# A change to a kernel

A Trainium2 kernel in raw Bass. Each change is traced through the code before it is run; then its result is given, and at the end why.

## The inputs

From the reference program:

~~~python
D_MODEL = 1024
BATCH = 1
SEQ = 256
DEPTH = 2
N_A_LAYERS = DEPTH // 2
N_B_LAYERS = DEPTH - N_A_LAYERS
HEAD_DIM = 64
A_HEADS = D_MODEL // (2 * HEAD_DIM)
A_VDIM = 2 * HEAD_DIM
A_QK_WIDTH = A_HEADS * 2 * HEAD_DIM
A_V_WIDTH = A_HEADS * A_VDIM
B_HEADS = D_MODEL // HEAD_DIM
B_WIDTH = B_HEADS * HEAD_DIM
FFN_HIDDEN = 256 * ((8 * D_MODEL // 3 + 255) // 256)
BLOCK_Q = 128
NUM_BUCKETS = 32
MAX_DISTANCE = 128
N_MOD = 9
EPS = 1e-6
DEPTH_2 = 1
N_MEM = 256
SC_WIDTH = D_MODEL
SC_KERNEL = 3
CF_WIDTH = D_MODEL
CF_KERNEL = 31
XA_HEADS = 4
XA_HEAD_DIM = D_MODEL // XA_HEADS
PEER_HEADS = 8
PEER_NKEYS = 128
PEER_TOPK = 16
PEER_QDIM = 256
PEER_HALF = PEER_QDIM // 2
PEER_EXPERTS = PEER_NKEYS * PEER_NKEYS
PEER_CHUNK = 128
IN_COLS = 3 * SC_WIDTH + 2 * CF_WIDTH + 2 * D_MODEL
_drawn_inputs = setup_inputs
def setup_inputs(seed=0):
    out = dict(first_inputs(seed))
    for name, value in second_inputs(seed + 1).items():
        if name != "x":
            out[name + "_2"] = value
    return out
def setup_inputs(seed=0):
    import zlib
    import numpy as np
    out = dict(_drawn_inputs(seed))
    spreads = {}
    factors = {'norm_g': 3.036,
     'a_lambda': 4.542,
     'a_subln_g': 3.97,
     'kv_ada_b': 3.365,
     'kv_norm_g': 4.913,
     'cf_b_pw1_2': 4.069,
     'cf_conv_b_2': 2.688,
     'cf_ln_g_2': 3.91,
     'cf_ln_b_2': 4.441,
     'cf_b_pw2_2': 3.095,
     'norm_xa_g_2': 8.0,
     'norm_mem_g_2': 7.204,
     'final_norm_g_2': 8.036,
     'norm_peer_g_2': 8.0,
     'peer_u_2': 2.673}
    for name, (base, spread) in spreads.items():
        noise = np.random.default_rng([zlib.crc32(name.encode()), seed]).standard_normal(out[name].shape)
        drawn = base * np.exp(spread * noise) if base else spread * noise
        out[name] = __import__('jax').numpy.asarray(drawn.astype(out[name].dtype))
    for name, factor in factors.items():
        out[name] = (out[name] * factor).astype(out[name].dtype)
    return out
~~~

## The kernel

This version passes the check below. Parts that the changes do not touch are left out, as marked.

~~~python
import math
from contextlib import ExitStack
import numpy as np
import concourse.bass as bass
from concourse import mybir
F32 = mybir.dt.float32
F32R = mybir.dt.float32r
U32 = mybir.dt.uint32
ACT = mybir.ActivationFunctionType
ALU = mybir.AluOpType
AX = mybir.AxisListType
P = 128
D = 1024
DC = D // P
SEQ = 256
TT = SEQ // P
FFN = 256 * ((8 * D // 3 + 255) // 256)
FC = FFN // P
HD = 64
A_HEADS = D // (2 * HD)
B_HEADS = D // HD
NB = 32
# ... lines 23 to 27 left out
PH, NK, TK = 8, 128, 16
SLOTS_PER_TILE = PH * TK
_COLS = [("c", 8), ("ada_b", 160), ("norm_g", 48), ("kv_norm_g", 8), ("final_g", 8), ("norm_mix_g", 8),
         ("cf_b_pw1", 16), ("sc_w", SCK * 8), ("cf_w", CFK * 8), ("cf_conv_b", 8), ("ln_g", 8), ("ln_b", 8),
         ("b_pw2", 8), ("norm_xa_g", 8), ("norm_mem_g", 8), ("norm_peer_g", 8), ("subln_g", 1),
         ("fgate_w", DC * B_HEADS)]
# ... lines 34 to 37 left out
ADA_TILES = 80
DIRECT = range(5, 8)
MOD_L0, MOD_KV, MOD_L1 = 0, 72, 88
G = COL["norm_g"]
NORMS = [(G, MOD_L0), (G + 8, MOD_L0 + 24), (G + 16, MOD_L0 + 48), (COL["kv_norm_g"], MOD_KV),
         (G + 24, MOD_L1), (G + 32, MOD_L1 + 24), (G + 40, MOD_L1 + 48),
         (COL["final_g"], None), (COL["norm_mix_g"], None), (COL["norm_mem_g"], None),
# ... lines 45 to 51 stand in the diff
WO_TILE = WO_K * P
_LIN = [("f00_in", 22, TILE, "ad"), ("f00_out", 16, WO_TILE, "d"),
        ("a_q", 4, TILE, "aa"), ("a_k", 4, TILE, "dd"), ("a_v", 4, TILE, "ad"), ("a_o", 4, TILE, "dd"),
        ("f01_in", 22, TILE, "ad"), ("f01_out", 16, WO_TILE, "d"),
        ("s_k", 4, TILE, "dd"), ("s_v", 4, TILE, "ad"),
        ("f10_in", 22, TILE, "ad"), ("f10_out", 16, WO_TILE, "d"),
        ("b_q", 4, TILE, "aa"), ("b_o", 4, TILE, "dd"),
# ... lines 59 to 134 left out
        self.eng, self.sem, self.n, self.i, self.step = eng, sem, 0, None, 0
# ... lines 136 to 141 left out
        self.i, self.step, self.start = i, step, self.n
# ... lines 143 to 146 left out
def build_program(nc, a, out):
    ctx = ExitStack()
    with ctx:
        def sb(name, shape, dt=F32):
            return ctx.enter_context(nc.sbuf_tensor(name, shape, dt))
        def sem(name):
            return ctx.enter_context(nc.semaphore(name))
# ... lines 154 to 171 left out
        HH = three(place("HH", HH_AT, DC * SEQ, F32R), DC)
        HL = three(place("HL", HL_AT, DC * SEQ, F32R), DC)
        YACC = three(place("YACC", HH_AT, 2 * D), 2)
        junk = three(place("junk", HL_AT, 2 * D), 2)
        SQ = three(place("SQ", SQ_AT, DC * SEQ), DC)
        XTOK = three(place("XTOK", SQ_AT, TT * D), TT)
        KS = three(place("KS", KS_AT, DC * SEQ), DC)
        bias = KS
        EH = three(place("EH", KS_AT, DC * SEQ, F32R), DC)
        CA2 = three(place("CA2", KS_AT, PH * TK * TK), PH)
        VS = three(place("VS", VS_AT, TT * D), TT)
        EL = three(place("EL", VS_AT, DC * SEQ, F32R), DC)
        HTOK = three(place("HTOK", VS_AT, TT * D), TT)
        X = three(place("X", X_AT, DC * SEQ), DC)
# ... lines 186 to 203 left out
        table_rep = work[0:NB + 1, 4096:5120].rearrange("p (h n) -> p h n", h=A_HEADS)
        onehot = work[0:NB + 1, 5120:5632]
# ... lines 206 to 211 left out
        fgate_b = sb("fgate_b", [B_HEADS, 1])
        f_z, f_t = SQ[0:B_HEADS, 0, :], SQ[0:B_HEADS, 1, :]
        f_sum = sb("f_sum", [B_HEADS, SEQ])
        f_neg = sb("f_neg", [B_HEADS, SEQ])
        subk = sb("subk", [P, 2, NK])
# ... lines 217 to 231 left out
        silu = wk(2 * FC * SEQ, 512, 2, SEQ)
        graw = wk(2 * FC * SEQ + 512, 512, 2, SEQ)
        stg = wk(0, 4096, A_HEADS, 512)
        T = wk(12288, 2048, DC, SEQ)
        QT = wk(0, 2048, DC, SEQ)
# ... lines 237 to 239 left out
        LG = wk(8192, 1024, 2, 2, SEQ)
        EX = (wk(9216, 1024, 2, 2, SEQ), wk(12288, 1024, 2, 2, SEQ))
        PR = wk(10240, 1024, 2, 2, SEQ)
        PT = (wk(11264, 1024, 2, 512), wk(13312, 1024, 2, 512))
        DQ = wk(2048, 2048, DC, SEQ)
        DK = wk(4096, 2048, DC, SEQ)
# ... lines 246 to 251 left out
        Z = wk(6400, 2048, DC, SEQ)
        SG = wk(8448, 2048, DC, SEQ)
        CG = wk(10496, 2048, DC, SEQ)
# ... lines 255 to 257 left out
        S = (wk(0, 2048, 2 * PH, NK), wk(2048, 2048, 2 * PH, NK))
        S2 = wk(4096, 2048, 2 * PH, NK)
        CA = wk(6144, 2048, PH, TK * TK)
        NS = HALF * TK
        QP = wk(8192, 4096, 2 * PH, SEQ)
# ... lines 263 to 283 left out
        DOT = mr(256, 2)
        CF = mr(256, 2)
        GS = mr(16)
        YS = mr(4)
        assert at_mr[0] <= 2 * TILE
        ps = ctx.enter_context(nc.psum_tensor("ps", [P, 8, 512], F32))
        ps_norm = ps[:, 4, 0:SEQ]
        ps_mod = ps[:, 7, 0:8]
        ps_direct = ps[:, 6, 0:2 * len(DIRECT)]
        ps_s = (ps[:, 5:7, :], ps[:, 2:5:2, :])
        PT_BANK = (7, 3)
        ps_f = ps[0:B_HEADS, 5, 0:SEQ]
        SUB_BANK = (1, 3, 0, 2)
        bias_rows = nc.dram_tensor("bias_rows", (A_HEADS, P * 512), F32).ap()
        def col(name, k=0, n=1):
            return prm[:, COL[name] + k:COL[name] + k + n]
        def slot(ring_, g, width=None):
            lo = (g % RING) * TILE
            return ring_[:, lo:lo + (TILE_WIDTH[g] if width is None else width)]
        def first_tile(n):
            if n < 4:
                return first[:, n * TILE:(n + 1) * TILE]
# ... lines 306 to 350 left out
        units_done = sem("units_done")
        freed = {"a": sem("freed_by_scalar"), "d": sem("freed_by_vector")}
# ... lines 353 to 380 left out
        s_ready = sem("s_ready")
# ... lines 382 to 395 left out
        def _(sp):
            sp.dma_start(table[0:NB, :], a["rel_bias"]).then_inc(small_loaded, 16)
            sp.dma_start(onehot[:, :], a["onehot"]).then_inc(small_loaded, 16)
# ... lines 399 to 404 left out
            def tiles(name, t0=0, n=None, i=None):
                ln = LIN[name]
                for t in range(t0, t0 + (ln.tiles if n is None else n)):
# ... lines 408 to 410 left out
                    src = a[name][t] if i is None else a[name][bass.ds(i * BODY + t, 1)].rearrange("a p f -> (a p) f")
                    sp.dma_start(slot(raw, g), src).then_inc(w_loaded[g % RING], 16)
# ... lines 413 to 428 left out
            for odd in range(2):
                sp.dma_start(DQ[64 * odd:64 * odd + 1, :, :], f_sum[odd:B_HEADS:2, :]).then_inc(decay_loaded, 16)
                sp.dma_start(DK[64 * odd + 1:64 * odd + 2, :, :], f_neg[odd:B_HEADS:2, :]).then_inc(decay_loaded, 16)
# ... lines 432 to 447 left out
        def _(pool):
# ... lines 449 to 466 left out
            def lows(name, src):
                for k in range(DC):
                    pool.wait_ge(hh_ready, SET[name] + k + 1)
                    nc.gpsimd.tensor_tensor(HL[:, k, :], src[:, k, :], f32(HH[:, k, :]), ALU.subtract
                                            ).then_inc(hl_ready, 1)
            def second_lows(name, src):
                for k in range(DC):
                    pool.wait_ge(eh_ready, ESET[name] + k + 1)
                    nc.gpsimd.tensor_tensor(EL[:, k, :], src[:, k, :], f32(EH[:, k, :]), ALU.subtract
# ... lines 476 to 487 left out
            def hidden(n, w_in, w_out, nxt):
                def one(j, i=None):
# ... lines 490 to 495 left out
                    nc.gpsimd.tensor_tensor(lo, graw[:, j % 2, :], f32(hi), ALU.subtract).then_inc(hidden_lo, 1)
# ... lines 497 to 511 left out
            pool.wait_ge(units_done, LIN["f10_out"].unit_end)
# ... lines 513 to 533 left out
            pool.wait_ge(units_done, LIN["pq"].unit_end)
            def gather(t, part, first, pairs):
                rows = (a["peer_u"], a["peer_v"])[part]
                seg = 2 * t + part
# ... lines 538 to 551 left out
            for t in range(TT):
                for half in range(2):
                    pool.wait_ge(idx_ready, 2 * t + half + 1)
                    gather(t, 0, half * N_GROUPS // 2, N_GROUPS // 4)
                gather(t, 1, 0, N_GROUPS // 2)
        @block.tensor
        def _(pe):
            mm, turn = nc.tensor.matmul, nc.tensor.transpose
            def freed_wait(q, i):
                if i is None:
                    e, n = FREE[q - BANKS]
                    pe.wait_ge(freed[e], n)
                    return
                e, n = FREE[q - BANKS + 2 * BODY]
                pe.wait_ge(freed[e], i * BODY + (n - BODY))
            def product(out_, whole, split, k0, k1, first, last, left=False):
                for k in range(k0, k1):
                    for n, (u, v_) in enumerate(((0, 0), (0, 1), (1, 0))):
                        ops = (whole(u, k), split(v_, k))
                        ins = mm(out_, ops[1] if left else ops[0], ops[0] if left else ops[1],
                                 start=(first and k == k0 and n == 0), stop=(last and k == k1 - 1 and n == 2))
                return ins
            def tile_wait(g, i=None):
                low_wait(pe, g, i)
            def wparts(g):
                k = DC if TILE_WIDTH[g] == TILE else WO_K
                return [slot(r, g).rearrange("p (k n) -> p k n", k=k) for r in (w_hi, w_lo)]
            def feat_tile(name, t, i=None, mid=None, new=None):
# ... lines 580 to 584 left out
                src = (EH, EL) if second else (HH, HL)
                if new is not None and t == 0:
                    hi_sem, lo_sem, n0 = (eh_ready, el_ready, ESET[new]) if second else (hh_ready, hl_ready, SET[new])
                    for part in range(2):
                        for m in range(2):
                            q = ln.chunk0 + m
                            if part == 0:
                                freed_wait(q, i)
                            for k in range(DC):
# ... lines 594 to 600 stand in the diff
                    return
                for m in range(2):
                    q = ln.chunk0 + 2 * t + m
# ... lines 604 to 610 stand in the diff
                    last.then_inc(units_done, 1)
            def tok_tile(name, t, mid=None):
                ln = LIN[name]
                g = ln.tile0 + t
                tile_wait(g)
                w = wparts(g)
                for m in range(TT):
                    q = ln.chunk0 + TT * t + m
# ... lines 619 to 625 stand in the diff
                pe.wait_ge(acc_ready, at(i, 4, summed(n)))
                if n >= 1:
                    pe.wait_ge(mods_ready, at(i, 4, summed(n) - 1))
                for m in range(2):
                    last = mm(ps_mod[:, m:m + 1], mod_acc[:, n % 2, 0, m * P:(m + 1) * P], ones[:, 0:1],
                              start=True, stop=True)
                last.then_inc(modsum_ready, 1)
            def norm_sum(n, ks=range(DC)):
                for k in ks:
# ... lines 635 to 639 left out
                    last = mm(ps_norm, ones[:, :], SQ[:, k, :], start=(k == 0), stop=(k == DC - 1))
                    if k == DC - 1:
                        last.then_inc(sumsq_ready, 1)
            def ffn(f, w_in, w_out, new, nxt, ada):
                ln = LIN[w_in]
                more = ada is not None
                pe.wait_ge(freed["a"], FREE[ln.chunk0][1] - 1)
                pe.wait_ge(freed["d"], FREE[ln.chunk0 + 1][1] - 1)
# ... lines 648 to 655 left out
                for t in range(16):
                    g = lo.tile0 + t
                    tile_wait(g)
                    m, half = t // 2, t % 2
                    q = lo.chunk0 + m
                    if half == 0:
                        freed_wait(q, None)
# ... lines 663 to 669 stand in the diff
                        mod_sum(ada + 14 + m - 1)
                norm_sum(nxt)
                if more:
                    pe.wait_ge(root_ready, RANK[nxt] + 1)
                    mod_sum(ada + 19)
            def residual(name, new, nxt):
                for t in range(4):
                    feat_tile(name, t, new=new)
                norm_sum(nxt)
            def attention(kind):
# ... lines 680 to 683 left out
                def scores(s):
                    c = s - s0
                    for qt in range(TT):
# ... lines 687 to 692 left out
                        for m in range(2):
                            o = ps_s[qt][:, m, 0:nk]
                            if kind == "X":
                                for e in range(2):
                                    cc = 4 * c + 2 * m + e
                                    last = mm(o, QT[:, cc, qt * P:(qt + 1) * P], kt[:, cc, 0:nk],
                                              start=(e == 0), stop=(e == 1))
                            else:
                                r = slice(64 * m, 64 * m + 64)
                                last = mm(o, QT[r, c, qt * P:(qt + 1) * P], kt[r, c, 0:nk],
                                          start=True, stop=(kind == "A"))
                                if kind == "B":
                                    r = slice(64 * m, 64 * m + 2)
                                    last = mm(o, DQ[r, c, qt * P:(qt + 1) * P], DK[r, c, 0:nk], start=False, stop=True)
                        last.then_inc(scores_done, 1)
                def turn_probs(s):
# ... lines 709 to 711 left out
                    for m in range(1 if kind == "A" else 2):
                        bank = PT_BANK[m]
                        blocks = [(0, 0), (0, 1), (1, 1)] if kind != "X" else [(0, 0), (0, 1), (1, 0), (1, 1)]
                        for b, (k, qt) in enumerate(blocks):
                            last = turn(ps[:, bank, b * P:(b + 1) * P], PR[:, qt, m, k * P:(k + 1) * P], ident[:, :])
                    last.then_inc(turned, 1)
                def values(s):
# ... lines 719 to 722 left out
                    if kind == "X":
                        for m in range(2):
                            for e in range(2):
                                f = (2 * c + m) * hw + e * P
                                for k in range(2):
                                    last = mm(ps[:, m, e * SEQ:(e + 1) * SEQ], v[:, k, f:f + P],
                                              PT[s % 2][:, m, k * SEQ:(k + 1) * SEQ], start=(k == 0), stop=(k == 1))
                    else:
                        for m in range(1 if kind == "A" else 2):
                            f = c * P + m * hw
                            rows = slice(m * hw, m * hw + hw)
                            mm(ps[rows, 0, 0:SEQ], v[:, 0, f:f + hw], PT[s % 2][:, m, 0:SEQ], start=True, stop=False)
                            last = mm(ps[rows, 0, P:SEQ], v[:, 1, f:f + hw], PT[s % 2][:, m, SEQ:SEQ + P],
                                      start=False, stop=True)
                    last.then_inc(pv_done, 1)
# ... lines 738 to 742 left out
                    turn_probs(s)
                    if s > s0:
                        values(s - 1)
                values(s1 - 1)
            pe.wait_ge(vec_consts, 1)
            pe.wait_ge(consts_ready, 3)
            pe.wait_ge(table_ready, 1)
# ... lines 750 to 756 stand in the diff
                if n < 6:
                    pe.wait_ge(first_loaded[n], 16)
                    w = first_tile(n)
                else:
                    pe.wait_ge(mod_loaded[n % 2], 16)
                    w = mod_ring[:, (n % 2) * TILE:(n % 2 + 1) * TILE]
                w = w.rearrange("p (k n) -> p k n", k=DC)
                for m in range(2):
                    c0 = 2 * (n - DIRECT[0]) + m
                    for k in range(DC):
                        last = mm(ps_direct[:, c0:c0 + 1], w[:, k, m * P:(m + 1) * P], c_act[:, k:k + 1],
                                  start=(k == 0), stop=(k == DC - 1))
                if n == DIRECT[-1]:
                    last.then_inc(direct_ready, 1)
# ... lines 771 to 779 left out
            pe.wait_ge(freed["a"], LIN["a_v"].freed_a)
            pe.wait_ge(freed["d"], LIN["a_v"].freed_d)
            attention("A")
            pe.wait_ge(attn_ready, STEP_END["A"])
            for b in range(4):
                pe.wait_ge(sub_sq, b + 1)
                mm(ps[:, SUB_BANK[b], :], ones[:, :], SQ[:, 2 * b:2 * b + 2, :], start=True, stop=True
# ... lines 787 to 794 left out
            fw = col("fgate_w", 0, DC * B_HEADS).rearrange("p (k n) -> p k n", k=DC)
            for k in range(DC):
                for n, part in enumerate((HH, HL)):
                    last = mm(ps_f, fw[:, k, :], f32(part[:, k, :]), start=(k == 0 and n == 0),
                              stop=(k == DC - 1 and n == 1))
            last.then_inc(fz_done, 1)
# ... lines 801 to 804 left out
            pe.wait_ge(freed["a"], LIN["b_q"].freed_a)
# ... lines 806 to 816 left out
            for t in range(4):
                feat_tile("mix_b", t)
                if t == 0:
                    for k in range(DC):
                        pe.wait_ge(conv_done, k + 1)
                        last = mm(ps_norm, ones[:, :], Z[:, k, :], start=(k == 0), stop=(k == DC - 1))
                    last.then_inc(mean_sum, 1)
            for k in range(DC):
                pe.wait_ge(ln_sq, k + 1)
                last = mm(ps_norm, ones[:, :], SQ[:, k, :], start=(k == 0), stop=(k == DC - 1))
            last.then_inc(ln_sum, 1)
# ... lines 828 to 837 left out
            for t in range(4):
                feat_tile("x_q", t, new="n10")
            pe.wait_ge(freed["a"], LIN["x_q"].freed_a)
            pe.wait_ge(freed["d"], LIN["x_v"].freed_d)
            attention("X")
            pe.wait_ge(attn_ready, STEP_END["X"])
            residual("x_o", "attX", N_PEER)
            def head_scores(h):
                pe.wait_ge(freed["a"], FREE[LIN["pq"].chunk0 + 2 * h + 1][1])
                for t in range(TT):
                    if h >= 2:
                        pe.wait_ge(s_ready, 2 * (h - 2) + t + 1)
                    if h == 0 and t == 0:
                        pe.wait_ge(sub_loaded, 16)
                    for p_ in range(2):
                        last = mm(ps[:, 3 + 2 * (h % 2) + t, p_ * NK:(p_ + 1) * NK], QP[:, 2 * h + p_, t * P:(t + 1) * P],
                                  subk[:, p_, :], start=True, stop=True)
                    last.then_inc(sub_scores, 1)
            for t in range(8):
                feat_tile("pq", t, new="n11", mid=(lambda: head_scores(t - 1)) if t else None)
            head_scores(7)
            for b in range(8):
                src, t, half = (T, X)[b // 4], (b // 2) % 2, b % 2
                if b >= 2:
                    pe.wait_ge(tok_ready, b - 1)
                for c in range(4):
                    last = turn(ps[:, b % 2, c * P:(c + 1) * P], src[:, 4 * half + c, t * P:(t + 1) * P], ident[:, :])
                last.then_inc(tok_turned, 1)
        @block.scalar
        def _(act):
            step = Chain(act, act_step)
            f = nc.scalar.activation
            def split(g, i=None):
# ... lines 871 to 873 left out
                if g >= RING:
                    act.wait_ge(units_done, at(i, 2 * BODY, TILE_UNIT[g - RING]))
                f(slot(w_hi, g), slot(raw, g), ACT.Copy).then_inc(hi_ready, 1)
            def preload(func):
                f(act_scratch[:, :], eps[:, :], func)
            def load_mod(n, i=None):
                act.wait_ge(acc_ready, at(i, 4, summed(n - 2)))
                src = a["ada"][n] if i is None else a["ada"][bass.ds(i * 4 + n, 1)].rearrange("a p f -> (a p) f")
                act.dma_start(mod_ring[:, (n % 2) * TILE:(n % 2 + 1) * TILE], src).then_inc(mod_loaded[n % 2], 16)
            def square(n, k, ready=None):
                if ready is not None:
                    act.wait_ge(freed["d"], ready)
# ... lines 886 to 905 left out
            def norm_high(n, second=False):
                for k in range(DC):
                    act.wait_ge(t_ready, 8 * n + k + 1)
                    if second:
                        f(EH[:, k, :], T[:, k, :], ACT.Copy).then_inc(eh_ready, 1)
                    else:
                        f(HH[:, k, :], T[:, k, :], ACT.Copy).then_inc(hh_ready, 1)
            def take(name, q, dst, func=ACT.Copy, **kw):
# ... lines 914 to 920 stand in the diff
                def slot_(t, i=None):
                    if more and t in (1, 2, 4, 5, 19, 20):
                        k = {1: 0, 2: 1, 4: 2, 5: 3, 19: 12, 20: 13}[t]
                        load_mod(ada + k + 2, i)
# ... lines 925 to 931 stand in the diff
                    split(ln.tile0 + t + 3, i)
                split(ln.tile0 + 2)
                with act.Fori(0, 3) as i:
                    for t in range(BODY):
                        slot_(t, i)
                for t in range(18, 22):
                    slot_(t)
# ... lines 939 to 949 left out
            def exps(s):
                par = s % 2
                kind = STEPS[s][0]
                for qt in range(TT):
# ... lines 954 to 957 left out
                    for m in range(2):
                        b = 2 * qt + m
                        src, sign = (ps_s[qt][:, m, 0:nk], 1.0) if kind == "X" else (LG[:, qt, m, 0:nk], -1.0)
                        last = f(EX[par][:, qt, m, 0:nk], src, ACT.Exp, bias=nmax[:, par, b:b + 1], scale=sign,
                                 accum_out=rowsum[:, par, b:b + 1])
                    last.then_inc(exp_ready, 1)
            def attention(kind):
                s0, s1 = STEP0[kind], STEP_END[kind]
                def output(s):
                    c = s - s0
                    act.wait_ge(pv_done, s + 1)
                    if kind == "X":
                        f(OT[:, 4 * c:4 * c + 4, :].rearrange("p (a b) n -> p a (b n)", a=2), ps[:, 0:2, :],
                          ACT.Copy).then_inc(attn_ready, 1)
                    else:
                        f(OT[:, c, :], ps[:, 0, 0:SEQ], ACT.Copy).then_inc(attn_ready, 1)
                    if kind != "A" or c % 2:
                        act.wait_ge(attn_ready, s + 1)
                    if kind == "X":
                        for k in range(4 * c, 4 * c + 4):
                            f(HH[:, k, :], OT[:, k, :], ACT.Copy).then_inc(hh_ready, 1)
                    elif kind == "B":
                        f(HH[:, c, :], OT[:, c, :], ACT.Copy).then_inc(hh_ready, 1)
# ... lines 981 to 983 left out
                for s in range(s0, s1):
# ... lines 985 to 990 left out
                    for m in range(1 if kind == "A" else 2):
                        last = f(PT[s % 2][:, m, 0:n], ps[:, PT_BANK[m], 0:n], ACT.Copy)
                    last.then_inc(probsT_ready, 1)
# ... lines 994 to 998 left out
                if n < 6:
                    act.dma_start(first_tile(n), a["ada"][n]).then_inc(first_loaded[n], 16)
                else:
                    act.dma_start(mod_ring[:, (n % 2) * TILE:(n % 2 + 1) * TILE], a["ada"][n]).then_inc(mod_loaded[n % 2], 16)
            act.wait_ge(vec_consts, 1)
            f(c_act[:, :], col("c", 0, DC), ACT.Silu).then_inc(c_ready, 1)
            act.wait_ge(lam_sum_ready, 1)
# ... lines 1006 to 1012 stand in the diff
            norm_root(0)
            act.wait_ge(freed["a"], 6)
            act.wait_ge(freed["d"], 2)
            act.dma_start(bias_rows.rearrange("h (p j) -> p h j", p=P), stg).then_inc(rows_written, 16)
            split(0)
            split(1)
            act.wait_ge(direct_ready, 1)
# ... lines 1020 to 1044 left out
            for b in range(4):
                act.wait_ge(sub_sum, b + 1)
                f(T[:, 2 * b:2 * b + 2, :].rearrange("p a n -> p (a n)"), ps[:, SUB_BANK[b], :], ACT.Sqrt, scale=1.0 / P,
                  bias=eps[:, :]).then_inc(sub_root, 1)
            for c in range(DC):
                act.wait_ge(sub_done, c // 2 + 1)
                f(HH[:, c, :], OT[:, c, :], ACT.Copy).then_inc(hh_ready, 1)
# ... lines 1052 to 1065 left out
            step(f(f_z, ps_f, ACT.Identity, bias=fgate_b[:, :]))
# ... lines 1067 to 1090 left out
            for c in range(DC):
                split(LIN["mix_a"].tile0 + 2 * c + 2)
                if c >= 2:
                    act.wait_ge(freed["d"], FREE[LIN["mix_a"].chunk0 + 4 * (c - 2) + 3][1])
                take("mix_a", 4 * c, T0[:, c % 2, :])
                split(LIN["mix_a"].tile0 + 2 * c + 3)
                take("mix_a", 4 * c + 2, T1[:, c % 2, :], ACT.Sigmoid, bias=col("cf_b_pw1", 8 + c))
            for t in range(8):
                split(LIN["mix_g"].tile0 + t + 2)
                for q in (2 * t, 2 * t + 1):
                    take("mix_g", q, SG[:, q, :] if q < DC else CG[:, q - DC, :], ACT.Sigmoid)
            def short_high(k):
                act.wait_ge(freed["d"], FREE[LIN["mix_b"].chunk0 + k][1])
                f(EH[:, k, :], C3[:, k, :], ACT.Copy).then_inc(eh_ready, 1)
            preload(ACT.Sqrt)
            for t in range(4):
# ... lines 1107 to 1110 left out
                if t == 1:
                    act.wait_ge(mean_sum, 1)
                    f(ZB, ps_norm, ACT.Copy, scale=1.0 / D).then_inc(mean_ready, 1)
# ... lines 1114 to 1122 left out
            for k in range(DC):
                act.wait_ge(ln_scaled, k // 4 + 1)
                f(Z[:, k, :], Z[:, k, :], ACT.Silu, scale=col("ln_g", k), bias=col("ln_b", k)).then_inc(ln_ready, 1)
            split(LIN["sc_out"].tile0 + 3)
            act.wait_ge(ln_ready, DC)
            act.wait_ge(units_done, LIN["mix_b"].unit_end)
            for k in range(DC):
                f(HH[:, k, :], Z[:, k, :], ACT.Copy).then_inc(hh_ready, 1)
            for t in range(2, 4):
                split(LIN["sc_out"].tile0 + t + 2)
            def merged_high(k):
                act.wait_ge(freed["d"], FREE[LIN["cf_out"].chunk0 + k][1])
                f(EH[:, k, :], SG[:, k, :], ACT.Copy).then_inc(eh_ready, 1)
# ... lines 1136 to 1158 left out
                split(LIN["x_q"].tile0 + t + 2)
                for q in (2 * t, 2 * t + 1):
                    take("x_q", q, QT[:, q, :], scale=(D // 4) ** -0.5)
            attention("X")
            residual("x_o", N_PEER)
            norm_root(N_PEER)
            norm_high(N_PEER)
            def sub_copies(h):
                for t in range(TT):
                    act.wait_ge(sub_scores, 2 * h + t + 1)
                    f(S[t][:, 2 * h:2 * h + 2, :].rearrange("p a n -> p (a n)"), ps[:, 3 + 2 * (h % 2) + t, 0:2 * NK],
                      ACT.Copy).then_inc(s_ready, 1)
            for t in range(8):
                split(LIN["pq"].tile0 + t + 2)
                for q in (2 * t, 2 * t + 1):
                    take("pq", q, QP[:, q, :])
                if t:
                    sub_copies(t - 1)
            sub_copies(7)
            for b in range(8):
                dst = (HTOK, XTOK)[b // 4]
                act.wait_ge(tok_turned, b + 1)
                f(dst[:, (b // 2) % 2, (b % 2) * 512:(b % 2 + 1) * 512], ps[:, b % 2, :], ACT.Copy).then_inc(tok_ready, 1)
# ... lines 1182 to 1198 left out
        def _(dve):
# ... lines 1200 to 1206 left out
            def mod_acc_tile(n, i=None):
# ... lines 1208 to 1215 left out
                for k in range(DC):
                    acc = mod_acc[:, s, k % 2, :]
                    if k < 2:
                        ins = v.tensor_scalar(acc, w[:, k, :], c_act[:, k:k + 1], None, ALU.mult)
                    else:
                        ins = v.scalar_tensor_tensor(acc, w[:, k, :], c_act[:, k:k + 1], acc, ALU.mult, ALU.add)
# ... lines 1222 to 1224 left out
            def mod_take(n, i=None):
                dve.wait_ge(modsum_ready, at(i, 4, summed(n)))
                if i is None:
                    dst, b = mods[:, 2 * n:2 * n + 2], col("ada_b", 2 * n, 2)
                else:
                    dst = mods[:, bass.ds(i * 8 + 2 * n, 2)]
                    b = prm[:, bass.ds(i * 8 + (COL["ada_b"] + 2 * n), 2)]
                v.tensor_tensor(dst, ps_mod[:, 0:2], b, ALU.add).then_inc(mods_ready, 1)
            def norm(n, src, name=None, mods_done=None, dst=None):
                g, m0 = NORMS[n]
                dst = T if dst is None else dst
                if m0 is not None:
                    dve.wait_ge(mods_ready, summed(mods_done - 1))
                    step(v.scalar_tensor_tensor(gain[:, :], mods[:, m0 + 8:m0 + 16], 1.0, prm[:, g:g + 8],
                                                ALU.add, ALU.mult))
# ... lines 1240 to 1246 left out
                for k in range(DC):
                    gk = prm[:, g + k:g + k + 1] if m0 is None else gain[:, k:k + 1]
                    v.scalar_tensor_tensor(dst[:, k, :], src[:, k, :], gk, rinv[:, :], ALU.mult, ALU.mult
                                           ).then_inc(t_ready, 1)
                if m0 is not None:
                    for k in range(DC):
                        low(k)
            def take(name, q, op):
# ... lines 1255 to 1261 stand in the diff
                def slot_(t, i=None):
                    acc = {0: 0, 1: 1, 3: 2, 4: 3, 18: 12, 19: 13}.get(t) if more else None
                    got = {1: 0, 2: 1, 4: 2, 5: 3, 19: 12, 20: 13}.get(t) if more else None
                    if acc is not None:
                        mod_acc_tile(ada + acc, i)
                    split(ln.tile0 + t + 2, i)
                    if got is not None:
                        mod_take(ada + got, i)
                    q = ln.chunk0 + 2 * t + 1
# ... lines 1271 to 1277 stand in the diff
                        step.enter(i, 4 * DC)
                    for t in range(BODY):
                        slot_(t, i)
                    if more:
                        step.leave(3)
                for t in range(18, 22):
                    slot_(t)
                dve.wait_ge(mods_ready, summed(ada + 13 if more else ADA_TILES - 1))
                step(v.tensor_scalar(half_gate[:, :], mods[:, gate0:gate0 + 8], 0.5, None, ALU.mult))
                lo = LIN[w_out]
                for m in range(DC):
# ... lines 1289 to 1296 left out
                    take(w_out, m, lambda p: v.scalar_tensor_tensor(
                        X[:, m, :], p, half_gate[:, m:m + 1], X[:, m, :], ALU.mult, ALU.add))
                split(lo.tile0 + 2 * DC + 1)
            def residual(name, gate0=None):
                for t in range(4):
                    split(LIN[name].tile0 + t + 2)
                    for q in (2 * t, 2 * t + 1):
                        if gate0 is None:
                            take(name, q, lambda p: v.tensor_tensor(X[:, q, :], p, X[:, q, :], ALU.add))
                        else:
                            take(name, q, lambda p: v.scalar_tensor_tensor(
                                X[:, q, :], p, mods[:, gate0 + q:gate0 + q + 1], X[:, q, :], ALU.mult, ALU.add))
            def logits(s):
                kind, c = STEPS[s]
                par = s % 2
                for qt in range(TT):
# ... lines 1313 to 1322 left out
                    for m in range(2):
                        last = v.tensor_tensor_reduce(out=LG[:, qt, m, 0:nk], in0=ps_s[qt][:, m, 0:nk], in1=b,
                                                      scale=-1.0, scalar=3.0e38, op0=ALU.add, op1=ALU.min,
                                                      accum_out=nmax[:, par, 2 * qt + m:2 * qt + m + 1])
                    last.then_inc(logits_ready, 1)
            def probs(s):
# ... lines 1329 to 1333 left out
                if kind == "A":
                    step(v.tensor_tensor(r, r, lam_vec[:, :], ALU.mult))
                if s:
                    dve.wait_ge(turned, s)
                if kind == "A":
                    for qt, nk in ((0, P), (1, SEQ)):
                        step(v.tensor_scalar(PR[:, qt, 0, 0:nk], EX[par][:, qt, 0, 0:nk], r[:, 2 * qt:2 * qt + 1], None,
                                             ALU.mult), lag=1)
                    for qt, nk in ((0, P), (1, SEQ)):
                        if qt:
                            dve.wait_ge(dve_step, step.n)
                        v.scalar_tensor_tensor(PR[:, qt, 0, 0:nk], EX[par][:, qt, 1, 0:nk], r[:, 2 * qt + 1:2 * qt + 2],
                                               PR[:, qt, 0, 0:nk], ALU.mult, ALU.add).then_inc(probs_ready, 1)
                    return
                for qt in range(TT):
                    nk = SEQ if kind == "X" or qt == 1 else P
                    v.tensor_tensor(PR[:, qt, :, 0:nk], EX[par][:, qt, :, 0:nk],
                                    r[:, 2 * qt:2 * qt + 2].unsqueeze(2).broadcast_to([P, 2, nk]), ALU.mult
# ... lines 1352 to 1362 left out
            step(v.memset(lam_vec[:, :], 1.0))
            dve.sem_inc(vec_consts, 1)
            dve.wait_ge(small_loaded, 64)
            v.tensor_copy(table_rep[:, :, :], table[:, :].unsqueeze(2).broadcast_to([NB + 1, A_HEADS, P])
                          ).then_inc(table_ready, 1)
            lp = lamp[:, :].rearrange("p (a b n) -> p a b n", a=2, b=2)
            step(v.tensor_tensor(lam_prod[:, :, :], lp[:, :, 0, :], lp[:, :, 1, :], ALU.mult))
# ... lines 1370 to 1376 stand in the diff
            step(v.tensor_tensor(lam_vec[:, 1:2], lam_exp[:, 1:2], lam_exp[:, 0:1], ALU.subtract))
            step(v.tensor_scalar(lam_vec[:, 1:2], lam_vec[:, 1:2], -LAM_INIT, None, ALU.add))
            step(v.tensor_copy(lam_vec[:, 3:4], lam_vec[:, 1:2]))
            step(v.tensor_scalar(sub_gain[:, :], col("subln_g"), 1.0 - LAM_INIT, None, ALU.mult))
            for n in range(DIRECT[0]):
                mod_acc_tile(n)
                if n:
# ... lines 1384 to 1389 left out
            step(v.tensor_tensor(mods[:, n0:n0 + n_], ps_direct, col("ada_b", n0, n_), ALU.add))
# ... lines 1391 to 1412 left out
            for b in range(4):
# ... lines 1414 to 1417 left out
                v.scalar_tensor_tensor(oq, oq, sub_gain[:, :], tq, ALU.mult, ALU.mult).then_inc(sub_done, 1)
# ... lines 1419 to 1435 left out
            step(v.tensor_tensor_scan(f_sum[:, :], f_t[:, :], f_z[:, :], 0.0, ALU.mult, ALU.add))
            v.tensor_scalar(f_neg[:, :], f_sum[:, :], -1.0, None, ALU.mult).then_inc(f_ready, 1)
# ... lines 1438 to 1450 left out
            norm(N_FINAL, X, dst=X)
# ... lines 1452 to 1455 left out
            def taps(c, k0, k1):
                for k in range(k0, k1):
                    dst = (Z, SQ)[k % 2]
                    step(v.scalar_tensor_tensor(dst[:, c, :], CV[:, c, k:k + SEQ], col("cf_w", 8 * k + c), dst[:, c, :],
                                                ALU.mult, ALU.add), lag=1)
            for c in range(DC):
                split(LIN["mix_a"].tile0 + 2 * c + 2)
                dve.wait_ge(freed["a"], FREE[mix + 4 * c][1])
                take("mix_a", 4 * c + 1, lambda p: v.tensor_tensor(U[:, c, SCK - 1:], p, T0[:, c % 2, :], ALU.mult))
                split(LIN["mix_a"].tile0 + 2 * c + 3)
                dve.wait_ge(freed["a"], FREE[mix + 4 * c + 2][1])
                take("mix_a", 4 * c + 3, lambda p: v.scalar_tensor_tensor(
                    CV[:, c, CFK - 1:], p, col("cf_b_pw1", c), T1[:, c % 2, :], ALU.add, ALU.mult))
                dve.wait_ge(freed["d"], FREE[mix + 4 * c + 3][1])
                w31 = lambda k: col("cf_w", 8 * k + c)
                step(v.tensor_scalar(Z[:, c, :], CV[:, c, 0:SEQ], w31(0), col("cf_conv_b", c), ALU.mult, ALU.add), lag=1)
                step(v.tensor_scalar(SQ[:, c, :], CV[:, c, 1:1 + SEQ], w31(1), None, ALU.mult), lag=1)
                taps(c, 2, EARLY_TAPS)
            for c in range(DC):
                w3 = lambda k: col("sc_w", 8 * k + c)
                step(v.tensor_scalar(C3[:, c, :], U[:, c, 0:SEQ], w3(0), None, ALU.mult), lag=1)
                taps(c, EARLY_TAPS, CFK)
                step(v.scalar_tensor_tensor(C3[:, c, :], U[:, c, 1:1 + SEQ], w3(1), C3[:, c, :], ALU.mult, ALU.add), lag=1)
                v.tensor_tensor(Z[:, c, :], Z[:, c, :], SQ[:, c, :], ALU.add).then_inc(conv_done, 1)
                dve.wait_ge(conv_done, c + 1)
                step(v.scalar_tensor_tensor(C3[:, c, :], U[:, c, 2:2 + SEQ], w3(2), C3[:, c, :], ALU.mult, ALU.add), lag=1)
            dve.wait_ge(dve_step, step.n)
            for t in range(4):
                split(LIN["mix_b"].tile0 + t + 2)
                for q in (2 * t, 2 * t + 1):
                    take("mix_b", q, lambda p: v.tensor_tensor(C3[:, q, :], p, C3[:, q, :], ALU.mult))
                if t == 1:
                    dve.wait_ge(mean_ready, 1)
                    for half in (slice(0, 4), slice(4, 8)):
                        v.tensor_tensor(Z[:, half, :], Z[:, half, :], ZB.unsqueeze(1).broadcast_to([P, 4, SEQ]),
# ... lines 1491 to 1493 left out
            for half in (slice(0, 4), slice(4, 8)):
                v.tensor_tensor(Z[:, half, :], Z[:, half, :], rinv[:, :].unsqueeze(1).broadcast_to([P, 4, SEQ]),
                                ALU.mult).then_inc(ln_scaled, 1)
            dve.wait_ge(freed["a"], LIN["mix_g"].freed_a)
            for t in range(4):
                split(LIN["sc_out"].tile0 + t + 2)
                for q in (2 * t, 2 * t + 1):
                    take("sc_out", q, lambda p: v.tensor_tensor(SG[:, q, :], p, SG[:, q, :], ALU.mult))
            for t in range(4):
                split(LIN["cf_out"].tile0 + t + 2)
# ... lines 1504 to 1510 stand in the diff
            residual("mix_out")
            for t in range(4):
                split(LIN["x_k"].tile0 + t + 2)
                if t == 0:
                    dve.wait_ge(hl_ready, SET["n9"] + DC)
                    norm(N_XA, X)
                for q in (2 * t, 2 * t + 1):
# ... lines 1518 to 1526 left out
            def head_best(t, h):
                dve.wait_ge(s_ready, 2 * h + t + 1)
                hps = (2 * h, 2 * h + 1)
                s_ = S[t]
# ... lines 1531 to 1548 left out
            def choose(t, half):
                hs = slice(half * HALF, (half + 1) * HALF)
                hp2 = slice(2 * half * HALF, 2 * (half + 1) * HALF)
                n_ = HALF * TK
                cs = slice(half * n_, (half + 1) * n_)
# ... lines 1554 to 1562 left out
                for src, side, dst, room in ((AF, 0, I0, S[t]), (BF, 1, I1, S2)):
                    eq = room[:, hp2, :].rearrange("p a n -> p (a n)").rearrange("p (c j) -> p c j", c=n_)
                    step(v.tensor_tensor(eq, src[:, cs].unsqueeze(2).broadcast_to([P, n_, TK]),
                                         iota16[:, :].unsqueeze(1).broadcast_to([P, n_, TK]), ALU.is_equal))
                    e4 = eq.rearrange("p (h k) j -> p h k j", h=HALF)
                    step(v.tensor_tensor(e4, e4, tif[:, :, side, :].unsqueeze(2).broadcast_to([P, HALF, TK, TK]), ALU.mult))
                    step(v.reduce_sum(dst[:, cs], eq, axis=AX.X))
                v.scalar_tensor_tensor(IDX[:, t, cs], I0[:, cs], float(NK), I1[:, cs], ALU.mult, ALU.add
                                       ).then_inc(idx_ready, 1)
            def gates(t):
# ... lines 1573 to 1576 left out
                step(v.tensor_tensor(gt, gt, GS[:, 8:16].unsqueeze(2).broadcast_to([P, PH, TK]), ALU.mult))
# ... lines 1578 to 1584 left out
            def dot(t, group, j, dst, i=None):
                dve.wait_ge(row_loaded[j], at(i, 16, 16 * (group + 1)))
                v.tensor_tensor_reduce(out=junk[:, j % 2, :], in0=rows_ring[:, j * D:(j + 1) * D], in1=HTOK[:, t, :],
                                       scale=1.0, scalar=0.0, op0=ALU.mult, op1=ALU.add, accum_out=dst
# ... lines 1589 to 1591 left out
            def weighted(t, first, n):
                seg = (2 * t + 1) * N_GROUPS + first
                with dve.Fori(0, n) as i:
# ... lines 1595 to 1597 left out
                    for j in range(GROUP):
                        dve.wait_ge(row_loaded[j], i * 16 + 16 * (seg + 1))
                        y = YACC[:, j % 2, :]
                        v.scalar_tensor_tensor(y, rows_ring[:, j * D:(j + 1) * D], coef16[:, j:j + 1], y,
                                               ALU.mult, ALU.add).then_inc(rows_free, 1)
# ... lines 1603 to 1614 left out
            for t in range(TT):
# ... lines 1616 to 1634 left out
                step(v.tensor_tensor(CF[:, t, :], DOT[:, t, :], GT[:, t, :], ALU.mult))
                if t == 0:
                    for part in range(N_GROUPS // 2):
                        weighted(t, 2 * part, 2)
                        if part < 2:
                            head_best(1, HALF + part)
                        if part == 2:
# ... lines 1642 to 1648 left out
                v.scalar_tensor_tensor(YO[:, t, :], YACC[:, 0, :], YS[:, 2 + t:3 + t], gfin,
                                       ALU.mult, ALU.mult).then_inc(yo_ready, 1)
# ... lines 1651 to 1659 left out
def kernel(**inputs):
# ... lines 1661 to 1675 left out
    def out_tiles(w):
        return w.reshape(2, WO_K, P, DC, P).transpose(3, 0, 2, 1, 4).reshape(2 * DC, P, WO_K * P)
    pairs = [m + half * FC for m in range(FC) for half in range(2)]
# ... lines 1679 to 1696 left out
    a["prm"] = cat([
# ... lines 1698 to 1702 left out
        x["fgate_w"].reshape(DC, P, B_HEADS).transpose(1, 0, 2).reshape(P, -1)], axis=1)
# ... lines 1704 to 1706 left out
    a["onehot"] = relative_buckets()
# ... lines 1708 to 1721 left out
~~~

## The check

Each version is built for the chip and then run in the instruction-level simulator with its race detector on. The run must end, and the outputs must be finite and agree with the reference within bounds. A version can fail by a data race, a semaphore race, a deadlock, NaN or inf, wrong values, a read of memory that it has not written, or a refusal by the build. The simulator fills memory that was never written with NaN and refuses most reads of bytes that still belong to an earlier tile.

## Change 1, to the kernel above

~~~diff
--- before.py
+++ after.py
@@ -45,7 +45,8 @@
          (COL["norm_xa_g"], None), (COL["norm_peer_g"], None)]
 N_FINAL, N_MIX, N_MEM, N_XA, N_PEER = 7, 8, 9, 10, 11
 RING = 3
-BANKS = 3
+OUT_BANKS = (0, 1, 2, 3, 5, 6)
+BANKS = len(OUT_BANKS)
 BODY = 6
 TILE = DC * 2 * P
 WO_K = FC // 2
@@ -594,7 +595,7 @@
                                 if m == 0:
                                     pe.wait_ge((hi_sem, lo_sem)[part], n0 + k + 1)
                                 for u in range(2 - part):
-                                    last = mm(ps[:, q % BANKS, 0:SEQ], w[u][:, k, m * P:(m + 1) * P], src[part][:, k, :],
+                                    last = mm(ps[:, OUT_BANKS[q % BANKS], 0:SEQ], w[u][:, k, m * P:(m + 1) * P], src[part][:, k, :],
                                               start=(part == 0 and k == 0 and u == 0), stop=(part == 1 and k == DC - 1))
                             if part == 1:
                                 last.then_inc(units_done, 1)
@@ -604,7 +605,7 @@
                     freed_wait(q, i)
                     if m == 1 and mid is not None:
                         mid()
-                    o = ps[:, q % BANKS, 0:SEQ]
+                    o = ps[:, OUT_BANKS[q % BANKS], 0:SEQ]
                     wk_ = lambda u, k: w[u][:, k, m * P:(m + 1) * P]
                     xk_ = lambda u, k: src[u][:, k, :]
                     last = product(o, wk_, xk_, 0, DC, True, True)
@@ -619,7 +620,7 @@
                     freed_wait(q, None)
                     if m == 1 and mid is not None:
                         mid()
-                    product(ps[:, q % BANKS, 0:2 * P], lambda u, k: w[u][:, k, :],
+                    product(ps[:, OUT_BANKS[q % BANKS], 0:2 * P], lambda u, k: w[u][:, k, :],
                             lambda u, k: (HH, HL)[u][:, k, m * P:(m + 1) * P], 0, DC, True, True, left=True
                             ).then_inc(units_done, 1)
             def mod_sum(n, i=None):
@@ -663,7 +664,7 @@
                     if m == 0:
                         pe.wait_ge(hidden_lo, 2 + FC * f + WO_K * (half + 1))
                     w = wparts(g)
-                    product(ps[:, q % BANKS, 0:SEQ], lambda u, k: w[u][:, k - WO_K * half, :],
+                    product(ps[:, OUT_BANKS[q % BANKS], 0:SEQ], lambda u, k: w[u][:, k - WO_K * half, :],
                             lambda u, k: (GUH, GUL)[u][:, k, :], WO_K * half, WO_K * (half + 1), half == 0, half == 1
                             ).then_inc(units_done, 1)
                     if more and half == 0 and 1 <= m <= 5:
@@ -750,7 +751,7 @@
             for h in range(A_HEADS):
                 if h >= BANKS:
                     freed_wait(h, None)
-                mm(ps[:, h % BANKS, :], table_rep[:, h, :], onehot, start=True, stop=True).then_inc(units_done, 1)
+                mm(ps[:, OUT_BANKS[h % BANKS], :], table_rep[:, h, :], onehot, start=True, stop=True).then_inc(units_done, 1)
             norm_sum(0)
             pe.wait_ge(c_ready, 1)
             for n in DIRECT:
@@ -914,7 +915,7 @@
                 q = LIN[name].chunk0 + q
                 act.wait_ge(units_done, CHUNK_UNIT[q])
                 assert FREE[q][0] == "a"
-                f(dst, ps[:, q % BANKS, 0:SEQ], func, **kw).then_inc(freed["a"], 1)
+                f(dst, ps[:, OUT_BANKS[q % BANKS], 0:SEQ], func, **kw).then_inc(freed["a"], 1)
             def ffn(n, w_in, w_out, nxt, ada):
                 ln = LIN[w_in]
                 more = ada is not None
@@ -925,7 +926,7 @@
                     q = ln.chunk0 + 2 * t
                     act.wait_ge(units_done, at(i, 2 * BODY, CHUNK_UNIT[q]))
                     act.wait_ge(freed["d"], at(i, BODY, FREE[q + 1][1] - 2))
-                    f(silu[:, t % 2, :], ps[:, q % BANKS, 0:SEQ], ACT.Silu).then_inc(freed["a"], 1)
+                    f(silu[:, t % 2, :], ps[:, OUT_BANKS[q % BANKS], 0:SEQ], ACT.Silu).then_inc(freed["a"], 1)
                     act.wait_ge(freed["d"], at(i, BODY, FREE[q + 1][1]))
                     dst = GUH[:, t, :] if i is None else GUH[:, bass.ds(i * BODY + t, 1), :].rearrange("p a n -> p (a n)")
                     f(dst, graw[:, t % 2, :], ACT.Copy).then_inc(hidden_hi, 1)
@@ -1006,7 +1007,7 @@
             f(lam_exp[:, :], lam_sum[:, :], ACT.Exp).then_inc(lam_exp_ready, 1)
             for h in (0, 2, 4, 5, 6, 7):
                 act.wait_ge(units_done, h + 1)
-                f(stg[:, h, :], ps[:, h % BANKS, :], ACT.Copy).then_inc(freed["a"], 1)
+                f(stg[:, h, :], ps[:, OUT_BANKS[h % BANKS], :], ACT.Copy).then_inc(freed["a"], 1)
             act.wait_ge(x_loaded, 16)
             for k in range(DC):
                 square(0, k)
@@ -1255,7 +1256,7 @@
                 q = LIN[name].chunk0 + q
                 dve.wait_ge(units_done, CHUNK_UNIT[q])
                 assert FREE[q][0] == "d"
-                op(ps[:, q % BANKS, 0:SEQ]).then_inc(freed["d"], 1)
+                op(ps[:, OUT_BANKS[q % BANKS], 0:SEQ]).then_inc(freed["d"], 1)
             def ffn(n, w_in, w_out, gate0, ada):
                 ln = LIN[w_in]
                 more = ada is not None
@@ -1271,7 +1272,7 @@
                     dve.wait_ge(units_done, at(i, 2 * BODY, CHUNK_UNIT[q]))
                     dve.wait_ge(freed["a"], at(i, BODY, FREE[q - 1][1]))
                     dve.wait_ge(hidden_lo, at(i, BODY, FC * n + t + 1))
-                    v.tensor_tensor(graw[:, t % 2, :], ps[:, q % BANKS, 0:SEQ], silu[:, t % 2, :], ALU.mult
+                    v.tensor_tensor(graw[:, t % 2, :], ps[:, OUT_BANKS[q % BANKS], 0:SEQ], silu[:, t % 2, :], ALU.mult
                                     ).then_inc(freed["d"], 1)
                 with dve.Fori(0, 3) as i:
                     if more:
@@ -1370,7 +1371,7 @@
             v.reduce_sum(lam_sum[:, :], lam_prod[:, :, :], axis=AX.X).then_inc(lam_sum_ready, 1)
             for h in (1, 3):
                 dve.wait_ge(units_done, h + 1)
-                v.tensor_copy(stg[:, h, :], ps[:, h % BANKS, :]).then_inc(freed["d"], 1)
+                v.tensor_copy(stg[:, h, :], ps[:, OUT_BANKS[h % BANKS], :]).then_inc(freed["d"], 1)
             dve.wait_ge(prm_loaded, 16)
             dve.wait_ge(c_ready, 1)
             dve.wait_ge(lam_exp_ready, 1)
@@ -1504,7 +1505,7 @@
                 for q in (2 * t, 2 * t + 1):
                     qq = LIN["cf_out"].chunk0 + q
                     dve.wait_ge(units_done, CHUNK_UNIT[qq])
-                    step(v.scalar_tensor_tensor(CG[:, q, :], ps[:, qq % BANKS, 0:SEQ], col("b_pw2", q), CG[:, q, :],
+                    step(v.scalar_tensor_tensor(CG[:, q, :], ps[:, OUT_BANKS[qq % BANKS], 0:SEQ], col("b_pw2", q), CG[:, q, :],
                                                 ALU.add, ALU.mult))
                     v.tensor_tensor(SG[:, q, :], SG[:, q, :], CG[:, q, :], ALU.add).then_inc(freed["d"], 1)
             norm(N_MEM, MEM)
~~~

### Trace

1. The hunks in order.
 - Constants: `BANKS = 3` becomes `OUT_BANKS = (0, 1, 2, 3, 5, 6)`, `BANKS` 6.
 - `feat_tile` (both paths), `tok_tile`, the `ffn` output products: PE writes move to `OUT_BANKS[q % BANKS]`.
 - Bias table products: chunks 0..7 go to banks 0,1,2,3,5,6,0,1, and `if h >= BANKS` now starts at 6.
 - ACT `take`, `ffn` slot and `stg` copies: the reads follow the same map.
 - DVE `take`, `ffn` slot, `stg` copies for h = 1, 3, and the `cf_out` read: same map.
 - `freed_wait` is not edited but now looks six chunks back. No semaphore or SBUF buffer is added.

2. Do producer and consumer agree on a bank? Each printed access maps the same q. In the FFN loop the body is 12 chunks and 12 % 6 = 0, so a bank picked from the Python q stays right for every `i`. That closes the indexing.

3. Is `freed_wait` right in the loop? `FREE[q - BANKS + 2 * BODY]` for q = chunk0 is chunk0 + 6, the fourth "a" free. The wait value is base_a + 4 - 6 = base_a - 2 at i = 0, too weak for the previous product by itself. The FFN entry covers that: `pe.wait_ge(freed["a"], FREE[ln.chunk0][1] - 1)` and its "d" twin demand every earlier free. At i = 1 the value is base_a + 4, exactly chunk0 + 6 read by ACT, which is the previous user of the bank of chunk0 + 12. At i = 2 it is base_a + 10, chunk0 + 18. Unrolled tiles 18..21 use `FREE[q - 6]` directly. The waits are weaker than before, so no new cycle arises.

4. Do deeper banks let SBUF buffers be overrun? `silu` is guarded by `act.wait_ge(freed["d"], at(i, BODY, FREE[q + 1][1] - 2))`, `graw` by `hidden_lo`, and `T0`/`T1` by the free of `mix_a` chunk 4*(c-2)+3. None uses `BANKS`. This closes.

5. The fixed PSUM users include `ps_norm` bank 4, `ps_mod` 7, `ps_direct` 6, `ps_s` 5, 6, 2, 4, `PT_BANK` 7, 3, `ps_f` 5, `SUB_BANK` 1, 3, 0, 2, subkey scores 3, 4, 5, 6. Banks 3, 5, 6 are newly shared with products. Banks 4 and 7 stay apart, so the norm and modulation sums are unaffected.

6. Startup: bias h = 5 is in bank 6, and `ps_direct` is bank 6. ACT copies h = 5 before its `square(0, k)` calls, and PE runs `norm_sum(0)` before the direct products. The square wait is in left-out lines; where it is present, ACT's FIFO puts the copy first. The first bank-6 product of `f00_in` is q = 11 (chunk0 = 8). It needs `hh_ready`, which follows `norm`, which follows the DVE read of `ps_direct` into `mods`. No fault shows.

7. Attention A: PE waits for `a_v` frees on both semaphores before, and on `attn_ready` `STEP_END["A"]` after, so bank 3, 5, 6 reads are finished. The `SUB_BANK` reads by ACT all precede its first `f(HH[:, c, :], OT...)`, whose `hh_ready` the `a_o` product awaits. This closes. X is guarded likewise by `x_q.freed_a`, `x_v.freed_d` and `attn_ready`.

8. The forget gate: `ps_f = ps[0:B_HEADS, 5, 0:SEQ]`. PE writes it with the `fw` matmuls, `last.then_inc(fz_done, 1)`, and ACT reads it in `step(f(f_z, ps_f, ACT.Identity, ...))`. Chunk numbers from the visible list: 8 bias, f00 44 + 8, a_* 32, f01 52, s_* 16, f10 52, so `b_q` starts at 212. 212 % 6 = 2, giving banks 2, 3, 5, 6, 0, 1, 2, 3. Chunk 214, tile 1 m = 0, lands in bank 5.

9. Does anything order that product after the ACT read? Its `freed_wait` is `FREE[208]`, a DVE free of `f10_out`, which precedes the norm. The weights of tile 1 can be split early: the FFN ends with `split(lo.tile0 + 2 * DC + 1)`, the second tile of the next linear. The old banks 0..2 never met bank 5. The `b_q` calls themselves lie in left-out lines, apparently 801 to 804, between the gate and `pe.wait_ge(freed["a"], LIN["b_q"].freed_a)`. An unseen wait there could close it, so this is a likely race, not the firmest one.

10. The subkey scores: `head_scores(t - 1)` is `mid` of `pq` tile t. It runs after chunk 2t is issued and before chunk 2t+1, and writes banks 3, 4 for an even head and 5, 6 for an odd one. The exact base depends on partly unseen sizes. The loops shown give mix_a 32, mix_g 16, mix_b, sc_out, cf_out, mix_out, x_k, x_q, x_o 8 each, and x_v is likely 8 too. With a fourth FFN of 52 and b_o: 228 + 52 + 32 + 16 + 64 = 392, and 392 % 6 = 2.

11. Trips by hand, banks of chunks 2t and 2t+1:
 - t = 1: 5, 6; head 0 uses 3, 4. Clean.
 - t = 2: 0, 1; head 1 uses 5, 6. Clean.
 - t = 3: 2, 3; head 2 uses 3, 4.
 - t = 4: 5, 6; head 3 uses 5, 6.
 - t = 7: 5, 6; head 6 uses 3, 4.

12. At t = 3, head 2 scores fill bank 3 columns 0..255, then chunk 7's product overwrites the same columns. `freed_wait(q, i)` came before `mid()`, and no `s_ready` wait follows. ACT takes chunks 6 and 7 and only then calls `sub_copies(2)`, so it copies the product as scores. That chain is ordered, so it yields wrong values.

13. At t = 4, chunk 8 sits in bank 5 and signals `units_done`. Then `head_scores(3)` waits only for `FREE[LIN["pq"].chunk0 + 2 * h + 1]`, chunk 7, and `s_ready` of head 1, and writes bank 5. ACT reads chunk 8 from bank 5 in `take("pq", 8, ...)`. Nothing orders this PE write with that ACT read. The Trainium skill's PSUM page says a TensorE write and a ScalarE read on one bank and quadrant at once raise a collision, and wants the bank guarded by semaphore. This race is in printed lines. A different even base only moves the t: chunk parity stays even, and the pairs (2, 3), (5, 6), (0, 1) meet both bank groups in six successive tiles.

14. Later use: `tok_turned` transposes use banks 0, 1. They start after `head_scores(7)` has waited for the last `pq` free, so they close.

15. Weighing: the bank-5 gate race in step 8 is met first if no hidden wait exists. The `head_scores(3)` race in step 13 is visible and unordered. The overwrite in step 12 is certain but shows only as values at comparison, after a race detector would have stopped. The forecast is a data race on PSUM between PE writes and ACT reads.

Verdict before the run: it fails with a data race (chance of passing: 2 in 100).

### Result

The version failed with a data race.

~~~text
PsumBankConflict: PSUM bank conflict (core 0): PE WRITE(ps) and the earlier Activation READ(ps) both use PSUM bank 5, partitions 0-31, and nothing orders them: the earlier instruction is Activation instruction #405 and engine PE is only synchronized with Activation instructions through #404.
Prior Instruction I-14082 : ACT Activation wait:S[units_done]>=171 out=[dt.float32@VS_64_set+256:[[2048, 128], [1, 256]]] in=[dt.float32@ps_set+2560:[[4096, 128], [1, 256]], 0, 1, 0] func=ActivationFunctionType.Copy  update:S[freed_by_scalar]++1
Current Instruction I-6469 :  PE Matmult out=[dt.float32@ps_set+2560:[[4096, 16], [1, 256]]] in=[dt.float32@HH_55_set:[[2048, 128], [1, 256]], dt.float32@prm_set+585:[[713, 128], [1, 16]]] start_tensor_calc=True stop_tensor_calc=False tile_size=(128, 32) tile_position=(0, 0) 
~~~

## Trying a fix

The message sets a PE write of `ps_f`, bank 5, against the earlier ACT copy #405 into `VS`, with PE synchronized only through #404. `units_done` 171 is chunk 154: 155 chunks plus 16 second-half units of two FFN outputs. It is `s_v`'s third, and 154 % 6 = 4 selects bank 5 through `OUT_BANKS`. Steps 8 and 9 looked at `b_q` instead. The gate needs an owner-free bank. Bank 4 carries no product and its `ps_norm` read precedes the gate's `HH`; a wait alone would leave chunk 160 in bank 5 too. The same slip stands in `head_scores`, steps 12 and 13: banks 3, 5, 6 now carry `pq`. Banks 4 and 7, one per token tile, suffice if each head waits for the previous head's copy.

~~~diff
--- before.py
+++ after.py
@@ -294,5 +294,5 @@
         ps_s = (ps[:, 5:7, :], ps[:, 2:5:2, :])
         PT_BANK = (7, 3)
-        ps_f = ps[0:B_HEADS, 5, 0:SEQ]
+        ps_f = ps[0:B_HEADS, 4, 0:SEQ]
         SUB_BANK = (1, 3, 0, 2)
         bias_rows = nc.dram_tensor("bias_rows", (A_HEADS, P * 512), F32).ap()
@@ -847,10 +847,10 @@
                 pe.wait_ge(freed["a"], FREE[LIN["pq"].chunk0 + 2 * h + 1][1])
                 for t in range(TT):
-                    if h >= 2:
-                        pe.wait_ge(s_ready, 2 * (h - 2) + t + 1)
+                    if h >= 1:
+                        pe.wait_ge(s_ready, 2 * (h - 1) + t + 1)
                     if h == 0 and t == 0:
                         pe.wait_ge(sub_loaded, 16)
                     for p_ in range(2):
-                        last = mm(ps[:, 3 + 2 * (h % 2) + t, p_ * NK:(p_ + 1) * NK], QP[:, 2 * h + p_, t * P:(t + 1) * P],
+                        last = mm(ps[:, 4 + 3 * t, p_ * NK:(p_ + 1) * NK], QP[:, 2 * h + p_, t * P:(t + 1) * P],
                                   subk[:, p_, :], start=True, stop=True)
                     last.then_inc(sub_scores, 1)
@@ -1168,5 +1168,5 @@
                 for t in range(TT):
                     act.wait_ge(sub_scores, 2 * h + t + 1)
-                    f(S[t][:, 2 * h:2 * h + 2, :].rearrange("p a n -> p (a n)"), ps[:, 3 + 2 * (h % 2) + t, 0:2 * NK],
+                    f(S[t][:, 2 * h:2 * h + 2, :].rearrange("p a n -> p (a n)"), ps[:, 4 + 3 * t, 0:2 * NK],
                       ACT.Copy).then_inc(s_ready, 1)
             for t in range(8):
~~~

The gate and the subkey scores leave every product bank. Bank 4's norm root is read before the `HH` that both need; bank 7's attention reads end before `pq`. The new wait in `head_scores(h)` needs only `sub_copies(h - 1)`, which ACT reaches after chunks already issued, so no cycle forms. The remaining risk is left-out code around the gate: a norm sum in bank 4 before ACT has read `ps_f`. That is unlikely, so a pass is expected. Chance of passing: 85 in 100.

The patched version passed the check.

The pass confirms that `ps_f` in bank 4 removes the reported conflict; the patched version was not run on a chip. It cures the fault, though "an owner-free bank" is wrong: `ps_norm = ps[:, 4, 0:SEQ]` uses it. That the norm read comes first rests on left-out lines. The subkey hunks were not tested alone; a head's scores now wait for the previous head's copy of that token tile.

## Why change 1 failed

The Trainium skill's PSUM page gives the deciding rule: accesses by two engines to one bank and quadrant need ordering. It measures `PSUM_COLLISION` and wrong reads where they overlap, so a chip is exposed. With `BANKS = 3`, products kept to banks 0 to 2 and never met `ps_f`. Afterwards the last ACT free that the `s_v` products wait for is `FREE[152]`, by chunk 158; chunk 159 waits for `FREE[153]`, a DVE free. The read that mattered, of chunk 154, is the next ACT free, and PE had not waited for it when it wrote `ps_f`.

The trace in hindsight. Step 8 finds the shared bank, but steps 8 and 9 take the wrong pair: a product of `b_q` after the gate's read. The true pair is an earlier read of an `s_v` product and the gate's own write. Step 9's `FREE[208]` is thus beside the fault, and the place of the `b_q` calls rests on left-out lines. The message also puts the gate before `f10_in`: that FFN's entry wait on `freed["a"]` would have covered #405. So the first bank-5 product after the gate is chunk 160, not 214. Step 15's "bank-5 gate race in step 8 is met first" repeats the wrong pair.

The overwrite of step 12 and the race of step 13 agree with the printed code, but the failing run stopped before them; base 392 rests partly on unseen list entries. Step 11's "Clean" at t = 2 looks only inside one tile: with that base, no printed wait orders the bank-5 write of `pq` chunk 8 after ACT's copy of head 1's scores from that bank. The patched version mends that place too.

To carry over. When a rotation of PSUM banks is widened, list every fixed user of each added bank and check both directions: the last product's read before the fixed write, and the fixed read before the next product. A deeper rotation also waits for fewer earlier reads.
